# A change to a kernel

A Trainium2 kernel in raw Bass. Each change is traced through the code before it is run; then its result is given, and at the end why.

## The inputs

From the reference program:

~~~python
D_MODEL = 1024
BATCH = 1
SEQ = 256
DEPTH = 2
DEC_BATCH = 8
DEC_SEQ = 16
PAST_LEN = 256
CHUNK = 64
N_HEADS = 16
HEAD_DIM = D_MODEL // N_HEADS
D_FF = 2816
CONV_K = 31
N_A = DEPTH // 2
N_B = DEPTH - N_A
N_SUB = 3
ALPHA = float((2 * DEPTH) ** 0.25)
BETA = float((8 * DEPTH) ** -0.25)
Q_BLOCK = 128
LN_EPS = 1e-5
kernel_name = 'yoco_conformer_fox_stream_step'
_drawn_inputs = setup_inputs
def setup_inputs(seed: int = 0) -> dict:
    key = jax.random.key(seed)
    ks = jax.random.split(key, 40)
    n = lambda i, shape, s: jax.random.normal(ks[i], shape, jnp.float32) * s
    D = D_MODEL
    return {
        'x_prompt': n(0, (BATCH, SEQ, D), 1.0),
        'x_sample': n(1, (DEC_BATCH, DEC_SEQ, D), 1.0),
        'cache_conv': n(2, (N_A, DEC_BATCH, CONV_K - 1, D), 0.5),
        'cache_k': n(3, (DEC_BATCH, PAST_LEN, N_HEADS, HEAD_DIM), 1.0),
        'cache_v': n(4, (DEC_BATCH, PAST_LEN, N_HEADS, HEAD_DIM), BETA),
        'cache_logf': jax.nn.log_sigmoid(3.0 + n(5, (DEC_BATCH, PAST_LEN, N_HEADS), 1.0)),
        'c_prompt': n(6, (BATCH, D), 1.0),
        'c_sample': n(7, (DEC_BATCH, D), 1.0),
        'w_ada': n(8, (DEPTH, D, N_SUB * 3 * D), 0.1 * D ** -0.5),
        'b_ada': n(9, (DEPTH, N_SUB * 3 * D), 0.01),
        'ln_g': 1.0 + n(10, (DEPTH, N_SUB, D), 0.01),
        'ln_b': n(11, (DEPTH, N_SUB, D), 0.01),
        'ffn_w_gate': n(12, (DEPTH, 2, D, D_FF), D ** -0.5),
        'ffn_w_up': n(13, (DEPTH, 2, D, D_FF), D ** -0.5),
        'ffn_w_down': n(14, (DEPTH, 2, D_FF, D), BETA * D_FF ** -0.5),
        'pw1_w': n(15, (N_A, D, 2 * D), D ** -0.5),
        'pw1_b': n(16, (N_A, 2 * D), 0.01),
        'dw_w': n(17, (N_A, CONV_K, D), CONV_K ** -0.5),
        'dw_b': n(18, (N_A, D), 0.01),
        'conv_ln_g': 1.0 + n(19, (N_A, D), 0.01),
        'conv_ln_b': n(20, (N_A, D), 0.01),
        'pw2_w': n(21, (N_A, D, D), BETA * D ** -0.5),
        'pw2_b': n(22, (N_A, D), 0.01),
        'w_ada_kv': n(23, (D, 2 * D), 0.1 * D ** -0.5),
        'b_ada_kv': n(24, (2 * D,), 0.01),
        'w_k': n(25, (D, D), D ** -0.5),
        'w_v': n(26, (D, D), BETA * D ** -0.5),
        'w_f': n(27, (D, N_HEADS), D ** -0.5),
        'b_f': jnp.linspace(1.0, 6.0, N_HEADS, dtype=jnp.float32) + n(28, (N_HEADS,), 0.01),
        'w_q': n(29, (N_B, D, D), D ** -0.5),
        'w_o': n(30, (N_B, D, D), BETA * D ** -0.5),
    }
def setup_inputs(seed=0):
    import zlib
    import numpy as np
    out = dict(_drawn_inputs(seed))
    spreads = {}
    factors = {'cache_logf': 8.0,
     'b_ada': 3.721,
     'pw1_b': 5.351,
     'dw_b': 8.0,
     'conv_ln_g': 8.0,
     'conv_ln_b': 8.0,
     'pw2_b': 7.823,
     'b_ada_kv': 3.964}
    for name, (base, spread) in spreads.items():
        noise = np.random.default_rng([zlib.crc32(name.encode()), seed]).standard_normal(out[name].shape)
        drawn = base * np.exp(spread * noise) if base else spread * noise
        out[name] = __import__('jax').numpy.asarray(drawn.astype(out[name].dtype))
    for name, factor in factors.items():
        out[name] = (out[name] * factor).astype(out[name].dtype)
    return out
~~~

## The kernel

This version passes the check below. Parts that the changes do not touch are left out, as marked.

~~~python
from contextlib import ExitStack
import numpy as np
import concourse.bass as bass
from concourse import mybir
F32 = mybir.dt.float32
F32R = mybir.dt.float32r
ALU = mybir.AluOpType
ACT = mybir.ActivationFunctionType
AX = mybir.AxisListType
P = 128
D = 1024
KT = D // P
SEQ = 256
DB, DS = 8, 16
T = SEQ + DB * DS
# ... lines 16 to 29 left out
RING = 4
# ... lines 31 to 37 left out
U_PW2 = U_PW1 + 2 * KT
U_FFN1 = U_PW2 + KT
# ... lines 40 to 42 left out
U_Q = U_FFN2 + FFN_UNITS
U_O = U_Q + KT
U_FFN3 = U_O + KT
N_UNITS = U_FFN3 + FFN_UNITS
V_L0, V_KV, V_L1, N_VEC = 0, 9, 11, 20
FIRST_CHUNKS = 8
BLOCKS = 2 * N_VEC - FIRST_CHUNKS // 2
FIRST = (0, 4, 1, 5, 2, 6, 3, 7)
PAR = {}
def _par(name, n):
    PAR[name] = (PAR["_end"][1], n)
    PAR["_end"] = (0, PAR["_end"][1] + n)
PAR["_end"] = (0, 0)
_par("ln_g", 7 * KT)
_par("ln_b", 7 * KT)
_par("cln_g", KT)
_par("cln_b", KT)
_par("b_ada", KT * N_VEC)
_par("pw1_b", 2 * KT)
_par("pw2_b", KT)
_par("dw_b", KT)
_par("b_f", 1)
N_PAR = PAR["_end"][1]
PARTS = ((0, 1), (1, 1), (2, 2), (4, 2), (6, 2))
C_ID, C_ONES, C_SELH, C_MP, C_MS, C_HEAD = 0, 128, 256, 512, 640, 656
N_CONST = 664
R_SELH, R_MP, R_MS, R_HEAD = (P + c - C_SELH for c in (C_SELH, C_MP, C_MS, C_HEAD))
N_ROUND = P + N_CONST - C_SELH
NCUM, NCS = DB * NK + SEQ, DB * NK
NCX = H * NCUM // P
JOBS = (("p", 0), ("p", 1), ("s", 0), ("p", 2), ("s", 1), ("p", 3), ("s", 2), ("p", 4), ("s", 3), ("p", 5), ("s", 4),
        ("p", 6), ("s", 5), ("p", 7), ("s", 6), ("s", 7))
NJ = len(JOBS)
AT = {job: n for n, job in enumerate(JOBS)}
RAW4 = ("raw0", "raw1", "raw0", "raw1")
GAP_A, GAP_B = ("raw0", "raw1", "H0", "H1"), ("H2", "L0", "L1", "L2")
# ... lines 79 to 85 stand in the diff
    for s, places in enumerate(PLACES):
        for kq, place in enumerate(places):
            before = seen.setdefault(place, [])
            uses.append((len(before), before[-1] if before else None))
            before.append(4 * s + kq)
    return uses
PIECE_USES = _piece_uses()
def build_program(nc, W, ADA0, ADA, par_d, con_d, x_d, c_d, conv_d, cw_d, kt_d, v_d, lf_d, wf_d,
                  y_o, kT_o, v_o, lf_o, conv_o, nc_d):
    with ExitStack() as ctx:
        place = [(nc.sbuf_base + 31) // 32 * 32]
        def at(name, shape, offset, dt=F32):
            return nc.alloc_sbuf_tensor_at(name, shape, dt, offset=offset)
        def sb(name, shape, dt=F32):
            n = int(np.prod(shape[1:])) * 4
            o = place[0]
            place[0] += (n + 31) // 32 * 32
            return at(name, shape, o, dt)
        def sem(name):
            return ctx.enter_context(nc.semaphore(name))
        xa = sb("xa", [P, KT, T])
        z = sb("z", [P, KT, T])
        hH = sb("hH", [P, KT, T], F32R)
        hL = sb("hL", [P, KT, T], F32R)
        raw = sb("raw", [P, RING, UNIT])
        wH = sb("wH", [P, RING, UNIT], F32R)
        wL = sb("wL", [P, RING, UNIT], F32R)
        araw = sb("araw", [P, 2, 2, 512])
        hid = place[0]
        hidH = sb("hidH", [P, FT, T], F32R)
        hidL = sb("hidL", [P, FT, T], F32R)
        BLK = KT * T * 4
        land = at("land", [P, FIRST_CHUNKS, 2, 4, 256], hid)
        h32 = at("h32", [P, KT, T], hid + 3 * BLK)
        uF = at("uF", [P, KT, UW], hid)
        taps4 = at("taps4", [P, 2, QUADS, P], hid + 4 * KT * UW)
# ... lines 122 to 132 left out
        hH_off = hH.manual_sbuf_range[0]
# ... lines 134 to 136 left out
        hL_off = hL.manual_sbuf_range[0]
# ... lines 138 to 201 left out
        bank = [ctx.enter_context(nc.psum_tensor(f"bank{i}", [P, 512], F32)) for i in range(8)]
# ... lines 203 to 213 left out
        piece_in = {p: sem(f"{p}_in") for p in ("raw0", "raw1", *GAP_B, *GAP_C, *GAP_E, *GAP_F, "H0", "H1", "D0", "D1")}
# ... lines 215 to 221 left out
            "sq_done", "sqs_done", "ys_done", "mean_ok", "var_ok"))
        ms_done, sd_done = sem("ms_done"), sem("sd_done")
        vr_done, rs_done, zc_done, zn_done = (sem(n) for n in (
            "vr_done", "rs_done", "zc_done", "zn_done"))
        mt_done, vt_done, m2_done, rc_done = (sem(n) for n in ("mt_done", "vt_done", "m2_done", "rc_done"))
        ab0_done, ab_done, hp_done, hs1_done, hs_done, hh_done, hl_done, xa_done = (sem(n) for n in (
            "ab0_done", "ab_done", "hp_done", "hs1_done", "hs_done", "hh_done", "hl_done", "xa_done"))
        sm_done = sem("sm_done")
        gm_done = sem("gm_done")
        ep1_done = sem("ep1_done")
        sg_done = [sem(f"sg_done{i}") for i in range(4)]
        prod = [sem(f"prod{i}") for i in range(4)]
        hidh = [sem(f"hidh{i}") for i in range(4)]
        hidl = [sem(f"hidl{i}") for i in range(4)]
        hist_ok, sig_done, u_done, cv_mm, convst_ok = (sem(n) for n in (
            "hist_ok", "sig_done", "u_done", "cv_mm", "convst_ok"))
        taps_in = [sem(f"taps_in{i}") for i in range(2)]
        u4_in = [sem(f"u4_in{i}") for i in range(3)]
        silu_done = sem("silu_done")
        kf_done, vs_done, f_mm, lf_chain, lfe_done, lfg_done, ncum_done, lfo_done = (sem(n) for n in (
            "kf_done", "vs_done", "f_mm", "lf_chain", "lfe_done", "lfg_done", "ncum_done", "lfo_done"))
        kv_out, nc_out, fin_out = sem("kv_out"), sem("nc_out"), sem("fin_out")
        nch_done, ncl_done, conr_done, ncp_in, ncs_in, ncr_done, ncx_in, ncx_out = (sem(n) for n in (
            "nch_done", "ncl_done", "conr_done", "ncp_in", "ncs_in", "ncr_done", "ncx_in", "ncx_out"))
        q_done, qp_done, qbd_done, nc_zero = (sem(n) for n in ("q_done", "qp_done", "qbd_done", "nc_zero"))
        ka_in, va_in, kn_in = sem("ka_in"), sem("va_in"), sem("kn_in")
        sk_in, sv_in = ([sem(f"{n}{i}") for i in range(2)] for n in ("sk_in", "sv_in"))
        turn_mm, turned = sem("turn_mm"), sem("turned")
        s_mm, nm_done, p_done, ri_done, pn_done, t_mm, pt_done, pv_mm, pv_free = (sem(n) for n in (
            "s_mm", "nm_done", "p_done", "ri_done", "pn_done", "t_mm", "pt_done", "pv_mm", "pv_free"))
        y_done = sem("y_done")
        GATE_VEC = [V_L0 + 2, V_L0 + 5, V_L0 + 8, V_L1 + 2, V_L1 + 5, V_L1 + 8]
        MODS = [(-1, 0, V_L0, False), (0, 1, V_L0 + 3, False), (2, 2, V_L0 + 6, False),
                (3, 3, V_KV, True), (3, 3, V_L1, False), (4, 4, V_L1 + 3, False), (5, 5, V_L1 + 6, False)]
        M_S0, M_S1, M_PW2, M_S2, M_KV, M_S3, M_S4, M_O, M_S5 = range(9)
        FFN_M = [M_S0, M_S2, M_S3, M_S5]
# ... lines 258 to 266 stand in the diff
            return P * (1 + half) if kind == "p" else NK
        def buffer(n, half):
            return 2 * (n % 2) + half
        def window(ap, q):
            return (ap[:, q:q + SEQ],
                    ap[:, HIST + SEQ:UROW].rearrange("p (b t) -> p b t", b=DB)[:, :, q:q + DS])
        def over_tokens(ap, k):
            return ap.unsqueeze(3).to_broadcast([P, k, DB, DS])
        def piece_tile(place):
            if place in GAP_C:
                return gap_c[int(place[-1])][:]
            return piece_at[place[:-1]][:, int(place[-1])]
        def eaten(q):
            return 2 + q + 1
        def last_in(places, s):
            return eaten(max(4 * b + kq for b in s for kq in range(4) if PLACES[b][kq][0] in places))
        def shifted_rows(queue, d, t):
            for g in range(4):
                queue.dma_start(u4[32 * t:32 * t + 32, d % 3, g, 0:UR], uF[32 * g:32 * g + 32, d, t:t + UR])\
                    .then_inc(u4_in[d % 3], 16)
        block = ctx.enter_context(nc.Block())
        @block.sync
        def _(sp):
            def w_unit(n, slot, wait=True):
                if wait:
                    sp.wait_ge(w_lo, n - (RING - 1))
                sp.dma_start(raw[:, slot, :], W[n]).then_inc(w_in[slot], 16)
            def w_units(n, count, wait=True):
                for j in range(count):
                    w_unit(n + j, j % RING, wait)
            def piece(s, kq):
                place, before = PLACES[s][kq], PIECE_USES[4 * s + kq][1]
                if before is not None and place[:3] == "raw":
                    sp.wait_ge(a_mm, eaten(before))
                sp.dma_start(piece_tile(place), ADA[4 * s + kq]).then_inc(piece_in[place], 16)
            def loop_piece(s, kq):
                sp.wait_ge(a_mm, 4 * s + kq + 1)
                sp.dma_start(araw[:, kq % 2], ADA[4 * s + kq]).then_inc(piece_in[RAW4[kq]], 16)
            def ffn(fi):
                u, (s, n_up, n_down) = FFN_U[fi], FFN_ADA[fi]
# ... lines 307 to 330 left out
                gap = FFN_GAP[fi]
                for m in range(24):
# ... lines 333 to 336 left out
                    elif late == 0 and t == 2 * n_down:
                        piece(gap[0], 0)
                        piece(gap[0], 1)
                    if m == 9:
                        sp.wait_ge(w_used, u + 44)
                    if 10 <= m < 12:
                        piece(gap[0], m - 8)
                    elif 12 <= m < 16:
                        piece(gap[1], m - 12)
                    w_unit(u + 48 + m, m % RING)
                sp.wait_ge(w_used, u + FFN_UNITS)
                for kq in range(4):
                    piece(gap[2], kq)
# ... lines 350 to 377 left out
            piece(B_CONV, 0)
            piece(B_CONV, 1)
            for i in range(4):
# ... lines 381 to 384 left out
                if i == 2:
                    piece(B_CONV, 2)
                    piece(B_CONV, 3)
                elif i == 3:
                    piece(B_CONV_GAP[0], 0)
                    piece(B_CONV_GAP[0], 1)
                    piece(B_CONV_GAP[2], 0)
            conv_tile(KT - 1)
            sp.wait_ge(w_used, U_PW2)
            for s, kq in ((0, 2), (0, 3), (1, 0), (1, 1), (1, 2), (1, 3)):
                piece(B_CONV_GAP[s], kq)
            sp.wait_ge(cv_mm, KT - 1)
            for kq in range(1, 4):
                piece(B_CONV_GAP[2], kq)
            w_units(U_PW2 + RING, RING)
            sp.wait_ge(convst_ok, 1)
            sp.dma_start(conv_o, conv_st[:]).then_inc(conv_out, 16)
            sp.wait_ge(a_mm, last_in("C", B_CONV_GAP))
            for kq in range(4):
                piece(B_PW2_GAP[0], kq)
            for kq in range(4):
                piece(B_PW2_GAP[1], kq)
            sp.wait_ge(conv_out, 16)
            for kq in range(4):
                piece(B_PW2_GAP[2], kq)
            ffn(1)
            sp.wait_ge(a_mm, last_in("H", FFN_GAP[1]))
# ... lines 412 to 423 left out
            ffn(2)
            w_units(U_Q + RING, RING)
            def stream_k(b):
                sp.dma_start(KTb[:, b % 2], kt_d[b]).then_inc(sk_in[b % 2], 16)
            def stream_v(b):
                sp.dma_start(Vb[:, b % 2], v_d[b].rearrange("(t p) n -> p t n", p=P)).then_inc(sv_in[b % 2], 16)
            def new_v(b):
                sp.dma_start(Vn[:, b % 2], v_o[SEQ + DS * b:SEQ + DS * b + DS, :]).then_inc(sv_in[b % 2], 16)
            sp.wait_ge(kv_out, 32)
            sp.dma_start(KA[:], kT_o[:, :, 0:SEQ]).then_inc(ka_in, 16)
            sp.dma_start(VA[:], v_o[0:SEQ, :].rearrange("(t p) n -> p t n", p=P)).then_inc(va_in, 16)
            sp.wait_ge(a_mm, last_in("rE", FFN_GAP[2]))
            sp.dma_start(Kn[:], kT_o[:, :, SEQ:T]).then_inc(kn_in, 16)
            sp.wait_ge(ncx_out, 32)
            sp.wait_ge(nc_zero, 1)
            sp.dma_start(ncR[0:H, NCS:].rearrange("p (h s) -> p h s", h=2),
                         nc_d[0:2, :, NCS:].rearrange("a (k h) s -> (a k) h s", h=2)).then_inc(ncp_in, 16)
            sp.wait_ge(nc_zero, 2)
            sp.dma_start(ncR[0:2 * H, 0:NCS], nc_d[0:2, :, 0:NCS].rearrange("a h n -> (a h) n")).then_inc(ncs_in, 16)
            sp.wait_ge(hl_done, 8 * M_S4 + 8)
            stream_k(0)
            stream_v(0)
            stream_k(1)
            stream_v(1)
            w_units(U_O, RING)
            sp.wait_ge(w_used, U_O)
            new_v(0)
            new_v(1)
            for b in range(2, DB):
                sp.wait_ge(s_mm, 2 * AT["s", b - 2] + 2)
                stream_k(b)
                sp.wait_ge(pv_mm, AT["s", b - 2] + 1)
                stream_v(b)
                new_v(b)
            w_units(U_O + RING, RING)
            sp.wait_ge(s_mm, 2 * NJ)
# ... lines 460 to 466 stand in the diff
                sp.wait_ge(y_done, g + 1)
                sp.dma_start(y_o[:, 2 * g:2 * g + 2], z[:, 2 * g:2 * g + 2]).then_inc(fin_out, 16)
            sp.wait_ge(fin_out, 64)
            sp.wait_ge(conv_out, 16)
        @block.gpsimd
        def _(pool):
            g = nc.gpsimd
            g.memset(qbd[:], 0.0).then_inc(init_pool, 1)
            def center(n, q):
                pool.wait_ge(cs_done, n + 1)
                if q == 2:
                    pool.wait_ge(xa_done, KT * (n + (n == 0)))
                if q == 0:
                    g.tensor_tensor(z[:, 0, :], z[:, 0, :], cS[:], ALU.subtract).then_inc(y0_done, 1)
                else:
                    ks = slice(2 * q, 2 * q + 2)
                    g.tensor_tensor(xa[:, ks, :], xa[:, ks, :], cS[:].unsqueeze(1).to_broadcast([P, 2, T]),
                                    ALU.subtract).then_inc(xcp_done, 1)
            def add_tile(n, k):
                pool.wait_ge(z_ready, 2 + KT * n + k + 1)
                if k == 2:
                    g.tensor_tensor(zs[:], z[:, 1, :], z[:, 2, :], ALU.add).then_inc(ys_done, 1)
                elif k > 2:
                    pool.wait_ge(ys_done, 5 * n + k - 2)
                    g.tensor_tensor(zs[:], zs[:], z[:, k, :], ALU.add).then_inc(ys_done, 1)
            def add_square(n, k):
                pool.wait_ge(sq_done, KT * n + k + 1)
                if k == 1:
                    g.tensor_tensor(sqs[:], sqb[:, 0], sqb[:, 1], ALU.add).then_inc(sqs_done, 1)
                else:
                    pool.wait_ge(sqs_done, 6 * n + k - 1)
                    g.tensor_tensor(sqs[:], sqs[:], sqb[:, k % 2], ALU.add).then_inc(sqs_done, 1)
            def sums(n):
                for q in (0, 2, 3):
                    center(n, q)
# ... lines 502 to 591 left out
        def _(act):
# ... lines 593 to 600 left out
            def shift(n):
                act.wait_ge(c_mm, n + 1)
                a.activation(cS[:], MEAN[:, 0:T], ACT.Copy, scale=float(KT)).then_inc(cs_done, 1)
            def square(n, k):
                if k == 0:
                    act.wait_ge(y0_done, n + 1)
                else:
                    act.wait_ge(z_ready, 2 + KT * n + k + 1)
                if k >= 2:
                    act.wait_ge(sqs_done, 6 * n + max(1, k - 2))
                a.activation(sqb[:, k % 2], z[:, k, :], ACT.Square).then_inc(sq_done, 1)
# ... lines 612 to 618 left out
            def split_h(m, mi, src, dst):
                if mi:
                    act.wait_ge(ab_done, mi)
                if mi in (1, 5):
                    act.wait_ge(a_mm, last_in("H", FFN_GAP[mi // 2]))
# ... lines 624 to 641 left out
            def ffn(fi):
# ... lines 643 to 653 left out
                n_ln = FFN_LN[fi]
# ... lines 655 to 657 left out
                for dd in range(KT):
                    for j in range(3):
# ... lines 660 to 662 left out
                        if j == 1 and dd > 1:
                            square(n_ln, dd - 1)
                    if dd == 0:
                        shift(n_ln)
                    elif dd == 1:
                        square(n_ln, 0)
                square(n_ln, KT - 1)
                mean_square(n_ln, (ACT.Sigmoid, None, None, None)[fi])
# ... lines 671 to 673 left out
            act.wait_ge(con_in, 32)
            a.activation(conR[:, 0:P], ident, ACT.Copy)
            a.activation(conR[:, P:N_ROUND], conS[:], ACT.Copy).then_inc(conr_done, 1)
            split_h(M_S0, 0, h32, hH)
            ffn(0)
            split_h(M_S1, 1, h32, hH)
            act.wait_ge(hl_done, 8 * M_S1 + 8)
            for d in range(KT):
                j, n = d % 2, U_PW1 + 2 * d
                if d == 3:
                    shift(1)
                act.wait_ge(w_used, n + 2)
                act.wait_ge(u_done, d + 1)
                a.activation(sg[:, j, :], bank[2 * j + 1][:, 0:T], ACT.Sigmoid,
                             bias=pcol("pw1_b", KT + d)).then_inc(sig_done, 1)
                refill(n + RING, 2 * j)
                refill(n + RING + 1, 2 * j + 1)
                act.wait_ge(u_done, 2 + d + 1)
                if d > 2:
                    act.wait_ge(cv_mm, d - 2)
                for t in range(2, 4):
                    shifted_rows(act, d, t)
                if d > 2:
                    square(1, d - 3)
            square(1, KT - 3)
            square(1, KT - 2)
            square(1, KT - 1)
            a.preload_act_table(ACT.Sqrt)
            mean_square(1, ACT.Silu)
            act.wait_ge(a_mm, last_in("H", B_CONV_GAP))
            for k0, nk in PARTS:
                act.wait_ge(zn_done, KT * 1 + k0 + nk)
                for k in range(k0, k0 + nk):
                    a.activation(h32[:, k, :], z[:, k, :], ACT.Silu, bias=pcol("cln_b", k),
                                 scale=pcol("cln_g", k)).then_inc(silu_done, 1)
                act.wait_ge(silu_done, k0 + nk)
# ... lines 710 to 720 stand in the diff
            projected(U_PW2, 2)
            split_h(M_S2, 2, h32, hH)
            act.wait_ge(conv_out, 16)
            ffn(1)
            split_h(M_KV, 3, kv32, kvH)
            for i in range(2):
                if i == 1:
                    act.wait_ge(lf_chain, 1)
                    a.activation(lf_e[:], lf_e[:], ACT.Exp, scale=-1.0).then_inc(lfe_done, 1)
                    act.wait_ge(lfe_done, 1)
                    a.activation(lf_g[:], lf_e[:], ACT.Ln, bias=1.0).then_inc(lfg_done, 1)
                for j in range(RING):
                    n = U_K + RING * i + j
                    act.wait_ge(w_used, n + 1)
                    a.activation(kF[:, RING * i + j, :], bank[j][:, 0:T], ACT.Copy).then_inc(kf_done, 1)
                    refill(n + RING, j)
            act.wait_ge(nc_out, 16)
            split_h(M_S3, 4, kv32, hH)
            for half in range(2):
                for j in range(RING):
                    n = U_V + RING * half + j
                    refill(n + RING, j)
                for t in range(3):
                    a.activation(vS[:, t, half * 512:(half + 1) * 512], bank[3 * half + t][:, :], ACT.Copy)\
                        .then_inc(vs_done, 1)
            act.wait_ge(ncx_in, 16)
            a.activation(ncXH[:], ncX[:], ACT.Copy).then_inc(nch_done, 1)
            act.wait_ge(kv_out, 32)
            ffn(2)
            split_h(M_S4, 5, h32, hH)
            def query(k):
                act.wait_ge(w_used, U_Q + k + 1)
                a.activation(q32[:, k, :], bank[k if k < RING else 7 - k % 2][:, 0:T], ACT.Copy, scale=HD ** -0.5)                    .then_inc(q_done, 1)
            def soft(n):
                kind, i = JOBS[n]
                for half in range(2):
# ... lines 757 to 777 left out
            for n in range(NJ + 1):
# ... lines 779 to 787 left out
                if 0 <= n - 4 < RING:
                    refill(U_O + n - 4, n - 4)
            act.wait_ge(turned, DB)
            for k0, nk in PARTS:
                if k0 == 4:
                    act.wait_ge(pv_free, NJ)
                a.activation(hH[:, k0:k0 + nk, :], z[:, k0:k0 + nk, :], ACT.Copy).then_inc(hh_done, nk)
            projected(U_O, 5)
            split_h(M_S5, 6, h32, hH)
# ... lines 797 to 804 left out
        def _(dve):
# ... lines 806 to 837 left out
            def normalise(n, h=None, gap=(), second=bank[5]):
# ... lines 839 to 869 left out
                if h:
                    if gap:
                        dve.wait_ge(a_mm, last_in("HL", gap) if any(PLACES[s][1][0] in "HL" for s in gap) else 2)
# ... lines 873 to 884 left out
                for s, out in zip(gap, (ADB, second, MEAN)):
                    modulation(s, out)
            def prepare_first(pair):
# ... lines 888 to 891 left out
                shift, scale = mods[:, 2 * pair:2 * pair + 2, :], mods[:, KT + 2 * pair:KT + 2 * pair + 2, :]
# ... lines 893 to 896 left out
                v.tensor_tensor(Bm[:, 0, ks], Bm[:, 0, ks], shift, ALU.add).then_inc(ab0_done, 1)
            def prepare(mi):
                _, e, vec, _ = MODS[mi]
                dve.wait_ge(a_mod, 1 + 2 * (vec + 2) - FIRST_CHUNKS // 2)
                shift, scale = mods[:, KT * vec:KT * vec + KT, :], mods[:, KT * vec + KT:KT * vec + 2 * KT, :]
# ... lines 902 to 905 left out
                v.tensor_tensor(Bm[:, mi % 2], Bm[:, mi % 2], shift, ALU.add).then_inc(ab_done, 1)
# ... lines 907 to 948 left out
            def ffn(fi):
                u, (s, n_up, n_down) = FFN_U[fi], FFN_ADA[fi]
                r, n_ln = FFN_SUB[fi], FFN_LN[fi]
# ... lines 952 to 974 left out
                for dd in range(KT):
# ... lines 976 to 979 left out
                    if dd == 1:
                        center(n_ln, 1, 1)
                        center(n_ln, 2, 2)
# ... lines 983 to 992 left out
                normalise(n_ln, NEXT_H[r], FFN_GAP[fi])
            PREP = {0: [1], 1: [2], 2: [3, 4], 3: [5], 4: [6], 5: []}
            NEXT_H = {0: (M_S1, h32, hH, hL), 1: (M_S2, h32, hH, hL), 2: (M_KV, kv32, kvH, kvL),
                      3: (M_S4, h32, hH, hL), 4: (M_S5, h32, hH, hL), 5: None}
# ... lines 997 to 1008 left out
            for pair in range(KT // 2):
                prepare_first(pair)
                for k0, nk in PARTS:
                    if k0 // 2 == pair:
                        rest(M_S0, h32, hH, hL, k0, nk)
# ... lines 1014 to 1041 left out
            modulation(B_CONV)
            conv_out_tile(KT - 1)
            normalise(1, (M_PW2, h32, hH, hL), B_CONV_GAP, bank[3])
            def projected(u, r, n_ln, with_bias, gap):
                gate(r)
                dve.wait_ge(xa_done, KT * (r + 1))
                for d in range(KT):
                    if d == 1:
                        center(n_ln, 1, 1)
                    if d == KT - 1:
                        for mi in PREP[r]:
                            prepare(mi)
                    dve.wait_ge(w_used, u + d + 1)
                    add_residual(r, d, bank[d % RING], d % 2, bias=pcol("pw2_b", d) if with_bias else None)
                    refill(u + RING + d, d % RING)
                    if d == 1:
                        center(n_ln, 2, 2)
                normalise(n_ln, NEXT_H[r], gap)
            projected(U_PW2, 1, 2, True, B_PW2_GAP)
# ... lines 1061 to 1082 left out
            rest_h(M_S3, kv32, hH, hL)
# ... lines 1084 to 1124 left out
                dve.wait_ge(turn_mm, b + 1)
                for hh in range(2):
                    rows = slice(HD * hh, HD * hh + HD)
                    src = bank[7][rows, 0:2 * P].rearrange("p (k c) -> p k c", k=KT)
                    op = v.tensor_copy(z[rows, :, SEQ + DS * b:SEQ + DS * b + DS], src[:, :, DS * hh:DS * hh + DS])
                op.then_inc(turned, 1)
            v.memset(ncR[:, NCS:], 0.0).then_inc(nc_zero, 1)
            v.memset(ncR[:, 0:NCS], 0.0).then_inc(nc_zero, 1)
            for n in range(U_Q + RING, U_O):
                refill(n, n % RING)
            dve.wait_ge(xa_done, 5 * KT)
            for n in range(NJ + 3):
                if n < NJ:
                    row_max(n)
                if 2 <= n < NJ + 2:
                    out(n - 2)
                if n < NJ:
                    norm(n)
                if 0 <= n - 4 < RING:
                    refill(U_O + n - 4, n - 4)
                if n >= 3 and JOBS[n - 3][0] == "s":
                    out_stream(n - 3)
            rest_h(M_O, z, hH, hL)
            projected(U_O, 4, 5, False, B_O_GAP)
            ffn(3)
        @block.tensor
        def _(pe):
            mm = nc.tensor.matmul
            def tile_w(ring, slot, k):
                return ring[:, slot, k * P:(k + 1) * P]
            def unit(n, slot, out, movH, movL, k0=0, nk=8, start=True, stop=True, ready=None):
                pe.wait_ge(w_lo, n + 1)
                for k in range(nk):
                    if ready is not None and k % 2 == 0:
                        pe.wait_ge(hl_done, KT * ready + k + 2)
                    for q, (w, m) in enumerate(((wH, movH), (wH, movL), (wL, movH))):
# ... lines 1161 to 1167 stand in the diff
                                start=k == 0 and q == 0, stop=k == KT - 1 and q == 2)
                    return op
                for k in range(KT - 2):
                    if k in before:
                        before[k]()
                    if k < 2:
# ... lines 1174 to 1185 stand in the diff
                for j in range(4):
                    op = mm(out[32 * j:32 * j + 32, 0:cols], cact[:, k, :], tile[:, cols * j:cols * j + cols],
                            start=start, stop=stop)
                return op
            def ada_piece(kq, tile, bank=ADB):
                for kk in range(2):
                    op = four_blocks(bank, P, tile[:, kk], 2 * kq + kk, kq + kk == 0, kq + kk == 4)
                op.then_inc(a_mm, 1)
            def body_piece(s, kq):
                if kq == 0:
                    pe.wait_ge(a_tv, s + 1)
                pe.wait_ge(piece_in[RAW4[kq]], 16 * PIECE_USES[4 * s + kq][0] + 16)
                ada_piece(kq, araw[:, kq % 2])
            def loop_piece(s, s0, kq):
                if kq == 0:
                    pe.wait_ge(a_tv, s + 1)
                pe.wait_ge(piece_in[RAW4[kq]], 32 * (s - s0) + 16 * PIECE_USES[4 * s0 + kq][0] + 16)
                ada_piece(kq, araw[:, kq % 2])
            def gap_block(n, s, place, second=bank[5]):
                out = (ADB, second, MEAN)[place]
                if place == 0:
                    pe.wait_ge(a_tv, s + 1)
                elif place == 2:
                    pe.wait_ge(ms_done, n + 1)
                for kq, where in enumerate(PLACES[s]):
                    pe.wait_ge(piece_in[where], 16 * PIECE_USES[4 * s + kq][0] + 16)
                    ada_piece(kq, piece_tile(where), out)
            def shift(n):
                pe.wait_ge(z_ready, 2 + KT * n + 1)
                mm(MEAN[:, 0:T], ones, z[:, 0, :], start=True, stop=True).then_inc(c_mm, 1)
            def stats(n, gap=(), second=bank[5]):
                pe.wait_ge(ys_done, 5 * (n + 1))
                mm(MEAN[:, 0:T], ones, zs[:], start=True, stop=False)
                pe.wait_ge(sqs_done, 6 * (n + 1))
                mm(VAR[:, 0:T], ones, sqs[:], start=True, stop=False)
                pe.wait_ge(z_ready, 2 + KT * (n + 1))
# ... lines 1222 to 1224 left out
                for place, s in enumerate(gap):
                    gap_block(n, s, place, second)
            def ffn(fi):
                u, (s, n_up, n_down) = FFN_U[fi], FFN_ADA[fi]
                m = FFN_M[fi]
                def gate_up(i, block=None, half=0):
                    for j in range(2):
                        f, n = 2 * i + j, u + 4 * i + 2 * j
                        pe.wait_ge(prod[fi], f + 1)
                        unit(n, 2 * j, bank[2 * j][:, 0:T], hH, hL)
                        unit(n + 1, 2 * j + 1, bank[2 * j + 1][:, 0:T], hH, hL)
# ... lines 1236 to 1238 left out
                lead(u, hH, hL, m, {0: first_two_pairs, 2: lambda: first_pair(2),
# ... lines 1240 to 1247 left out
                for dd in range(KT):
                    pe.wait_ge(z_ready, KT * FFN_LN[fi] + dd + 1)
                    for j, (k0, nk) in enumerate(DOWN_K):
                        n = u + 2 * FT + 3 * dd + j
                        pe.wait_ge(hidl[fi], k0 + nk)
                        unit(n, (3 * dd + j) % RING, bank[4 + dd % 2][:, 0:T], hidH, hidL, k0, nk,
# ... lines 1254 to 1257 left out
                        if j == 0 and dd == 1:
                            shift(FFN_LN[fi])
                stats(FFN_LN[fi], FFN_GAP[fi])
# ... lines 1261 to 1270 left out
                    op.then_inc(a0_mm, 1)
            def first_two_pairs():
                first_pair(0)
                first_pair(1)
            ffn(0)
            def taps(d):
                s, out = d % 2, bank[4 + d % 2]
                pe.wait_ge(taps_in[s], 16 * (d // 2) + 16)
                pe.wait_ge(u4_in[d % 3], 256 * (d // 3) + 256)
                pe.wait_ge(z_ready, 2 + KT + d - 1)
                for part in range(2):
                    for q in range(QUADS):
                        for g in range(4):
                            rows = slice(32 * g, 32 * g + 32)
                            src = window(u4[:, d % 3, g], 4 * q)[part]
                            acc = out[rows, 0:SEQ] if part == 0 else \
                                out[rows, SEQ:T].rearrange("p (b t) -> p b t", b=DB)
                            op = mm(acc, taps4[:, s, q, rows], src, start=q == 0, stop=q == QUADS - 1)
                op.then_inc(cv_mm, 1)
            for d in range(KT):
                j, n = d % 2, U_PW1 + 2 * d
                if d == 0:
                    lead(U_PW1, hH, hL, M_S1)
                elif d > 1:
                    pe.wait_ge(u_done, d + 1)
                    unit(n, 2 * j, bank[2 * j][:, 0:T], hH, hL)
                    if d == 3:
                        shift(1)
                    unit(n + 1, 2 * j + 1, bank[2 * j + 1][:, 0:T], hH, hL)
                if d in (4, 6):
                    body_piece(B_CONV, d - 4)
                    body_piece(B_CONV, d - 3)
                if d > 1:
                    taps(d - 2)
            taps(KT - 2)
            taps(KT - 1)
# ... lines 1307 to 1321 stand in the diff
            pe.wait_ge(a_tv, FFN_GAP[1][2] + 2)
            for k in range(KT):
                op = mm(bank[6][0:H, 0:T], wf[:, k, :], kv32[:, k, :], start=k == 0, stop=k == KT - 1)
            op.then_inc(f_mm, 1)
            for j in range(RING):
                pe.wait_ge(kf_done, j + 1)
                unit(U_K + RING + j, j, bank[j][:, 0:T], kvH, kvL)
            for half in range(2):
                if half == 0:
                    pe.wait_ge(kf_done, KT)
                for j in range(RING):
                    n = U_V + RING * half + j
                    pe.wait_ge(w_lo, n + 1)
                    for t in range(3):
                        tok = slice(P * t, P * t + P)
                        for kk in range(2):
                            k = 2 * j + kk
                            for q, (h, w) in enumerate(((kvH, wH), (kvH, wL), (kvL, wH))):
                                op = mm(bank[3 * half + t][:, :], h[:, k, tok],
                                        w[:, j, 512 * kk:512 * kk + 512],
                                        start=k == 0 and q == 0, stop=k == KT - 1 and q == 2)
                    op.then_inc(w_used, 1)
            pe.wait_ge(vs_done, 4)
            ffn(2)
            lead(U_Q, hH, hL, M_S4)
            pe.wait_ge(a_tv, FFN_GAP[2][2] + 2)
            pe.wait_ge(conr_done, 1)
            def scores(n):
                kind, i = JOBS[n]
                s = i % 2
                if n == 0:
                    pe.wait_ge(ka_in, 16)
                    pe.wait_ge(ncr_done, 1)
                if n < 2:
                    pe.wait_ge(q_done, 2 * n + 2)
                if kind == "p":
# ... lines 1358 to 1410 left out
                            for t in range(1 + half):
                                c0 = (hh * (1 + half) + t) * P
                                op = mm(bank[6][rows, cols], VA[:, t, P * i + HD * hh:P * i + HD * hh + HD],
                                        turned_p[:, half, c0:c0 + P], start=t == 0, stop=t == half)
                    else:
                        for t in range(3):
                            rr = P if t < 2 else DS
                            for kk in range(4):
                                pair = slice(P * (4 * half + kk), P * (4 * half + kk) + P)
                                V = Vb[:, s, t, pair] if t < 2 else Vn[:, s, pair]
                                c0 = t * P + 32 * kk
                                op = mm(bank[6][32 * kk:32 * kk + 32, cols], turned_p[0:rr, half, c0:c0 + 32], V,
                                        start=t == 0, stop=t == 2)
                op.then_inc(pv_mm, 1)
            def turn(n):
                _, b = JOBS[n]
                pe.wait_ge(pv_free, n + 1)
                pe.wait_ge(turned, b)
                for half in range(2):
                    op = nc.tensor.transpose(bank[7][:, P * half:P * half + P], om[:, half, :], ident)
                op.then_inc(turn_mm, 1)
            def query(k):
                if k > RING + 1:
                    pe.wait_ge(q_done, k - 1)
                unit(U_Q + k, k % RING, bank[7 - k % 2][:, 0:T], hH, hL)
            query(RING)
            query(RING + 1)
            for n in range(NJ + 3):
                if n < NJ:
                    scores(n)
                if n >= 3 and JOBS[n - 3][0] == "s":
                    turn(n - 3)
                if 2 <= n < NJ + 2:
                    values(n - 2)
                if 1 <= n <= NJ:
                    transposes(n - 1)
# ... lines 1447 to 1453 stand in the diff
    return w.reshape(k, P, n, P).transpose(2, 1, 0, 3)
def _cols(a):
    return np.ascontiguousarray(a.reshape(-1, P).T)
def _weight_stream(i):
    W = np.zeros((N_UNITS, P, UNIT), np.float32)
    def ffn(u, l, j):
        gu = W[u:u + 2 * FT].reshape(FT, 2, P, KT, P)
        gu[:, 0] = _tiles(i["ffn_w_gate"][l, j])
        gu[:, 1] = _tiles(i["ffn_w_up"][l, j])
        down = _tiles(i["ffn_w_down"][l, j])
        for q, (k0, nk) in enumerate(DOWN_K):
            W[u + 2 * FT + q:u + FFN_UNITS:3, :, 0:nk * P] = down[:, :, k0:k0 + nk].reshape(KT, P, nk * P)
    def square(u, w):
        W[u:u + KT] = _tiles(w).reshape(KT, P, UNIT)
    ffn(U_FFN0, 0, 0)
    pw1 = _tiles(i["pw1_w"][0]).reshape(2, KT, P, UNIT)
    W[U_PW1:U_PW2:2], W[U_PW1 + 1:U_PW2:2] = pw1[0], pw1[1]
    square(U_PW2, i["pw2_w"][0])
    ffn(U_FFN1, 0, 1)
    square(U_K, i["w_k"])
    W[U_V:U_V + KT] = i["w_v"].reshape(4, 2, P, 2, 512).transpose(3, 0, 2, 1, 4).reshape(KT, P, UNIT)
    ffn(U_FFN2, 1, 0)
    square(U_Q, i["w_q"][0])
    square(U_O, i["w_o"][0])
    ffn(U_FFN3, 1, 1)
    return W
def _tap_blocks(w):
    taps = np.zeros((4 * QUADS, D), np.float32)
    taps[:CK] = w
    cw = np.zeros((KT, 4, 32, QUADS, 4, 32), np.float32)
    c = np.arange(32)
    cw[:, :, c, :, :, c] = taps.reshape(QUADS, 4, KT, 4, 32).transpose(4, 2, 1, 0, 3)
    return cw.reshape(KT, P, QUADS * P)
def _constants():
    con = np.zeros((P, N_CONST), np.float32)
    r = np.arange(P)
# ... lines 1490 to 1498 left out
def kernel(**inputs):
# ... lines 1500 to 1517 left out
    n0 = 256 * FIRST_CHUNKS
    ada0 = ada[:, 0:n0].reshape(2, 4, P, FIRST_CHUNKS, 2, 4, 32).transpose(3, 0, 2, 1, 5, 4, 6)
    ada1 = ada[:, n0:].reshape(4, 2, P, BLOCKS, 4, 4, 32).transpose(3, 0, 2, 1, 5, 4, 6)
# ... lines 1521 to 1552 left out
~~~

## The check

Each version is built for the chip and then run in the instruction-level simulator with its race detector on. The run must end, and the outputs must be finite and agree with the reference within bounds. A version can fail by a data race, a semaphore race, a deadlock, NaN or inf, wrong values, a read of memory that it has not written, or a refusal by the build. The simulator fills memory that was never written with NaN and refuses most reads of bytes that still belong to an earlier tile.

## Change 1, to the kernel above

~~~diff
--- before.py
+++ after.py
@@ -79,7 +79,7 @@
 GAP_C = ("C0", "C1", "C2", "C3")
 GAP_E, GAP_D, GAP_F = ("E0", "E1", "E2", "E3"), ("raw0", "raw1", "D0", "D1"), ("D2", "D3", "D4", "D5")
 PLACES = (6 * [RAW4] + [GAP_A, GAP_B, GAP_E] + [RAW4] + [GAP_A, GAP_B, GAP_C] + [GAP_D, GAP_F, GAP_E]
-          + 6 * [RAW4] + [GAP_A, GAP_B, GAP_E] + 6 * [RAW4] + [GAP_A, GAP_B, GAP_E] + [GAP_D, GAP_F])
+          + 6 * [RAW4] + [GAP_A, GAP_B, GAP_E] + 5 * [RAW4] + [GAP_A, GAP_B, GAP_E] + [GAP_D, GAP_F, GAP_E])
 assert len(PLACES) == BLOCKS
 def _piece_uses():
     seen, uses = {}, []
@@ -258,9 +258,9 @@
         FFN_U = [U_FFN0, U_FFN1, U_FFN2, U_FFN3]
         FFN_LN = [0, 3, 4, 6]
         FFN_SUB = [0, 2, 3, 5]
-        FFN_ADA = [(0, 5, 1), (16, 5, 1), (25, 5, 1), (36, 0, 0)]
-        FFN_GAP = [(6, 7, 8), (22, 23, 24), (31, 32, 33), ()]
-        B_CONV, B_CONV_GAP, B_PW2_GAP, B_O_GAP = 9, (10, 11, 12), (13, 14, 15), (34, 35)
+        FFN_ADA = [(0, 5, 1), (16, 5, 1), (25, 5, 0), (36, 0, 0)]
+        FFN_GAP = [(6, 7, 8), (22, 23, 24), (30, 31, 32), ()]
+        B_CONV, B_CONV_GAP, B_PW2_GAP, B_O_GAP = 9, (10, 11, 12), (13, 14, 15), (33, 34, 35)
         def streams(ap):
             return ap.rearrange("p k (b t) -> p k b t", b=DB)
         def width(kind, half):
@@ -460,7 +460,7 @@
             piece(B_O_GAP[0], 0)
             piece(B_O_GAP[0], 1)
             sp.wait_ge(pv_free, NJ)
-            for s, kq in ((0, 2), (0, 3), (1, 0), (1, 1), (1, 2), (1, 3)):
+            for s, kq in ((0, 2), (0, 3), (1, 0), (1, 1), (1, 2), (1, 3), (2, 0), (2, 1), (2, 2), (2, 3)):
                 piece(B_O_GAP[s], kq)
             ffn(3)
             for g in range(4):
@@ -710,11 +710,12 @@
                 a.activation(hH[:, k0:k0 + nk, :], h32[:, k0:k0 + nk, :], ACT.Copy).then_inc(hh_done, nk)
             def projected(u, n_ln):
                 for d in range(KT):
+                    if d > 1:
+                        square(n_ln, d - 1)
                     refill(u + RING + d, d % RING)
-                    if d == 0:
+                    if d == 1:
                         shift(n_ln)
-                    else:
-                        square(n_ln, d - 1)
+                        square(n_ln, 0)
                 a.preload_act_table(ACT.Sqrt)
                 square(n_ln, KT - 1)
                 mean_square(n_ln, ACT.Silu)
@@ -1161,7 +1162,7 @@
                         op = mm(out, tile_w(w, slot, k), m[:, k0 + k, :],
                                 start=start and k == 0 and q == 0, stop=stop and k == nk - 1 and q == 2)
                 op.then_inc(w_used, 1)
-            def lead(n0, movH, movL, ready, before={}):
+            def lead(n0, movH, movL, ready, before={}, units=RING):
                 def three(j, k):
                     for q, (w, m) in enumerate(((wH, movH), (wH, movL), (wL, movH))):
                         op = mm(bank[j][:, 0:T], tile_w(w, j, k), m[:, k, :],
@@ -1174,12 +1175,12 @@
                         pe.wait_ge(hl_done, KT * ready + k + 1)
                     elif k % 2 == 0:
                         pe.wait_ge(hl_done, KT * ready + k + 2)
-                    for j in range(RING):
+                    for j in range(units):
                         if k == 0:
                             pe.wait_ge(w_lo, n0 + j + 1)
                         three(j, k)
                 pe.wait_ge(hl_done, KT * ready + KT)
-                for j in range(RING):
+                for j in range(units):
                     three(j, KT - 2)
                     three(j, KT - 1).then_inc(w_used, 1)
             def four_blocks(out, cols, tile, k, start, stop):
@@ -1307,15 +1308,16 @@
             pe.wait_ge(u_done, 2 + KT)
             stats(1, B_CONV_GAP, bank[3])
             pe.wait_ge(u_done, 2 + KT)
-            def projected(u, n_ln, m, gap):
-                for d in range(KT):
+            def projected(u, n_ln, m, gap, together):
+                lead(u, hH, hL, m, units=together)
+                for d in range(together, KT):
+                    if d == max(2, together):
+                        shift(n_ln)
                     if d >= RING:
                         pe.wait_ge(z_ready, 2 + KT * n_ln + d - RING + 1)
-                    unit(u + d, d % RING, bank[d % RING][:, 0:T], hH, hL, ready=m if d == 0 else None)
-                    if d == 1:
-                        shift(n_ln)
+                    unit(u + d, d % RING, bank[d % RING][:, 0:T], hH, hL)
                 stats(n_ln, gap)
-            projected(U_PW2, 2, M_PW2, B_PW2_GAP)
+            projected(U_PW2, 2, M_PW2, B_PW2_GAP, 3)
             ffn(1)
             lead(U_K, kvH, kvL, M_KV)
             pe.wait_ge(wf_in, 16)
@@ -1447,7 +1449,7 @@
                 if n == 0:
                     query(RING + 2)
                     query(RING + 3)
-            projected(U_O, 5, M_O, B_O_GAP)
+            projected(U_O, 5, M_O, B_O_GAP, 2)
             ffn(3)
 def _tiles(w):
     k, n = w.shape[0] // P, w.shape[1] // P
~~~

### Trace

1. The hunks, in order.
- `PLACES`: the last long run of RAW4 falls from 6 blocks to 5, and GAP_E is appended at the end.
- Index constants: `FFN_ADA[2]` becomes `(25, 5, 0)`, `FFN_GAP[2]` becomes `(30, 31, 32)`, and `B_O_GAP` becomes `(33, 34, 35)`.
- sync queue: four more pieces, of block 35, go to E0 to E3 after `pv_free` reaches NJ.
- ACT `projected`: `shift` and `square(n_ln, 0)` move to d = 1; `square(n_ln, d - 1)` now comes before the refill.
- PE `lead`: a new parameter `units`.
- PE `projected`: starts with `lead` over `together` units (3 for U_PW2, 2 for U_O), and `shift` moves to d = max(2, together).
- The two calls of PE `projected` pass the new argument.

2. Block count. The new list is 6 + 3 + 1 + 3 + 3 + 6 + 3 + 5 + 3 + 3 = 36. BLOCKS = 2*20 - 4 = 36, so the assert holds. The numbering is: 0–5 loop, 6–8 gap, 9 conv, 10–12, 13–15, 16–21 loop, 22–24, 25–29 loop, 30–32 (A, B, E), 33–35 (D, F, E). These agree with the new tuples.

3. Which modulation vector does each block make? Host side, `n0 = 256 * FIRST_CHUNKS` = 2048 columns, that is vectors 0 and 1; the remaining blocks take 4*4*32 = 512 columns each. Vector v ≥ 2 is therefore blocks 2(v-2) and 2(v-2)+1. Vector 17 is blocks 30 and 31, vector 18 is 32 and 33, vector 19 is 34 and 35.

4. Who consumes them, and when? DVE `prepare(mi)` runs `dve.wait_ge(a_mod, 1 + 2 * (vec + 2) - FIRST_CHUNKS // 2)`, then reads the shift and scale of vectors vec and vec+1 from `mods`. The counting of `a_mod` is in a left-out line, so it is calibrated from the schedule:
- `ffn(0)`, r = 0: `PREP[0]` = [1], vec 3, wait 1 + 10 - 4 = 7. Blocks 0–5 (5 + 1) come before it: 1 + 6 = 7.
- `projected(U_PW2)`, r = 1: mi 2, vec 6, wait 13. Blocks 0–12 come before it, more than the 12 needed.
- `ffn(1)`, r = 2: mi 4, vec V_L1 = 11, wait 23. Blocks 0–21 come before it: 1 + 22 = 23.
The reading of one base increment and one per block fits, and it matches the data mapping of step 3.

5. `ffn(2)` after the change: r = 3, `PREP[3]` = [5], vec 14, wait 1 + 32 - 4 = 29, blocks 0–27. The loop now covers 25–29, giving 1 + 30 = 31. Taking a block away from the down phase leaves this consumer satisfied.

6. `projected(U_O, 4, 5, False, B_O_GAP)` on DVE: r = 4, `PREP[4]` = [6], and MODS[6] is `(5, 5, V_L1 + 6, False)`, vec 17. The wait is 1 + 2*19 - 4 = 35, meaning blocks 0–33. Before the change block 33 was the last of `FFN_GAP[2]`, so 35 was reached at the end of `ffn(2)`. After it, `ffn(2)` ends with block 32, and the count stands at 1 + 33 = 34.

7. Can block 33 arrive before that wait? On DVE, the wait sits in `if d == KT - 1: for mi in PREP[r]: prepare(mi)`, before `add_residual` of d = 7. The modulation of block 33 is called from `normalise(n_ln, NEXT_H[r], gap)`, in the statement `for s, out in zip(gap, (ADB, second, MEAN)): modulation(s, out)`, which follows the whole loop. DVE issues its own stream in order, as the Trainium skill's PSUM page states (its queue is strict FIFO), so the later modulation cannot pass the earlier wait.

8. Could some other engine or hidden line produce block 33 early? The product for block 33 is made on PE by `gap_block`, called from `stats(n_ln, gap)`. There, `pe.wait_ge(z_ready, 2 + KT * (n + 1))` comes before the gap loop; with n = 5 it wants 2 + 48 = 50, all eight residual tiles. `ys_done` 30 wants them as well, because POOL `add_tile` waits on `z_ready` up to k = 7. Tile 7 comes from DVE `add_residual` at d = 7, which stands behind the `prepare(6)` wait. The cycle is DVE wait `a_mod` 35 → `modulation(33)` → PE block 33 → `z_ready` 50 → DVE `add_residual` d = 7 → the same DVE wait. DVE lines 1084 to 1124 are partly left out, but no line there could use block 33 before PE has made it.

9. Does the wait being slack change the result? Even if `a_mod` counted otherwise, the scale half in block 33 would not yet be in `mods` at that read. The calibration in step 4 is tight at 7 and 23, so the hang is what the lines support.

10. PE `lead` for U_PW2: units 0–2 go to banks 0–2, with `w_lo` waits n0 + 1 to n0 + 3. The waits on `hl_done` are KT*ready + 1, + 2, then pairs, then + 8, and each unit gives one `w_used`. Unit 3 follows with `shift` before it, waiting on `z_ready` 2 + 8*2 + 1 = 19, which DVE reaches at d = 0 after `w_used` U_PW2 + 1. No cycle arises: DVE at d = 1 calls `center`, fed by ACT `shift` at d = 1, fed by `c_mm`. Of the units, ACT refills 4 and 5 before it need only 0 and 1 used.

11. ACT order: d = 1 does shift, square 0; d = 2 does square 1 before refill 6; the tail does square 7. All eight squares occur once. `square(n, 1)` waits on `z_ready` for tile 1, which needs only the centring on DVE. It closes.

12. The new E pieces: E0–E3 are loaded after `pv_free` NJ. What shares those bytes in the attention part stands in left-out lines, and so does the definition of `t` and `late`, which the case n_down = 0 needs. Neither can be decided here, and both matter less than the cycle, since `piece` for block 35 does not supply block 33 to DVE.

13. Weighing: the ring change on PE and ACT holds. Moving block 33 into the gap after the output projection puts it behind a consumer on the same in-order engine. `prepare(6)` wants 35 while 34 is available, on every schedule. The forecast is that the run stops at the output projection, with DVE waiting on `a_mod` and PE on `z_ready`.

Verdict before the run: it deadlocks (chance of passing: 4 in 100).

### Result

The version deadlocked.

~~~text
DeadlockException: Deadlock detected!
simulate(): machine quiescent with 16 timeline(s) still parked — deadlock:
  Core 0: DVE waits for an instruction of its own.
  The program has branches, so an instruction said to be still to come may never run.
  Core 0: DVE is stuck at I-5157 (TensorScalarPtr, kernel.py:905): a_mod (Sem150) is 34 and must be >= 35. DVE I-5214 (TensorTensor, kernel.py:823) would add 1, but comes 40 instructions after this wait, on the same engine; 2 more instructions would add to it.
  Core 0: PL is stuck at I-1706 (EventSemaphore, just before kernel.py:519): ab_done (Sem176) is 5 and must be >= 6. DVE I-5161 (TensorTensor, kernel.py:907) would add 1, but comes 2 instructions after I-5157, where DVE is stuck.
  Core 0: SP is stuck at I-1072 (DMACopy, kernel.py:293): w_lo (Sem121) is 263 and must be >= 264. DVE I-5169 (TensorTensor, kernel.py:815) would add 1, but comes 7 instructions after I-5157, where DVE is stuck; 28 more instructions would add to it.
  Core 0: PE is stuck at I-12037 (Matmult, kernel.py:1223): z_ready (S
~~~

## Trying a fix

Steps 6 to 8 found this fault: DVE I-5157 in `prepare(6)` sees `a_mod` 34, needs 35, and I-5214 follows it. The down phase has to make block 33 again, so the block schedule goes back; the `lead`, `shift` and `square` hunks stay. The PE line is cut.

~~~diff
--- before.py
+++ after.py
@@ -80,5 +80,5 @@
 GAP_E, GAP_D, GAP_F = ("E0", "E1", "E2", "E3"), ("raw0", "raw1", "D0", "D1"), ("D2", "D3", "D4", "D5")
 PLACES = (6 * [RAW4] + [GAP_A, GAP_B, GAP_E] + [RAW4] + [GAP_A, GAP_B, GAP_C] + [GAP_D, GAP_F, GAP_E]
-          + 6 * [RAW4] + [GAP_A, GAP_B, GAP_E] + 5 * [RAW4] + [GAP_A, GAP_B, GAP_E] + [GAP_D, GAP_F, GAP_E])
+          + 6 * [RAW4] + [GAP_A, GAP_B, GAP_E] + 6 * [RAW4] + [GAP_A, GAP_B, GAP_E] + [GAP_D, GAP_F])
 assert len(PLACES) == BLOCKS
 def _piece_uses():
@@ -259,7 +259,7 @@
         FFN_LN = [0, 3, 4, 6]
         FFN_SUB = [0, 2, 3, 5]
-        FFN_ADA = [(0, 5, 1), (16, 5, 1), (25, 5, 0), (36, 0, 0)]
-        FFN_GAP = [(6, 7, 8), (22, 23, 24), (30, 31, 32), ()]
-        B_CONV, B_CONV_GAP, B_PW2_GAP, B_O_GAP = 9, (10, 11, 12), (13, 14, 15), (33, 34, 35)
+        FFN_ADA = [(0, 5, 1), (16, 5, 1), (25, 5, 1), (36, 0, 0)]
+        FFN_GAP = [(6, 7, 8), (22, 23, 24), (31, 32, 33), ()]
+        B_CONV, B_CONV_GAP, B_PW2_GAP, B_O_GAP = 9, (10, 11, 12), (13, 14, 15), (34, 35)
         def streams(ap):
             return ap.rearrange("p k (b t) -> p k b t", b=DB)
@@ -461,5 +461,5 @@
             piece(B_O_GAP[0], 1)
             sp.wait_ge(pv_free, NJ)
-            for s, kq in ((0, 2), (0, 3), (1, 0), (1, 1), (1, 2), (1, 3), (2, 0), (2, 1), (2, 2), (2, 3)):
+            for s, kq in ((0, 2), (0, 3), (1, 0), (1, 1), (1, 2), (1, 3)):
                 piece(B_O_GAP[s], kq)
             ffn(3)
~~~

With 31, 32 and 33 in `FFN_GAP[2]`, `a_mod` reaches 35 before `projected(U_O, 4, 5, False, B_O_GAP)` starts, so `prepare(6)` passes. The block total stays 36 and all piece places are those of the passing kernel. What remains new is `lead` over 3 and 2 units, the later `shift`, and on ACT `square` before the refill; the failed run already got through all of them up to the last residual tile. A race or wrong value hidden behind the stop is the remaining risk, and a small one. Chance of passing: 93 in 100.

The patched version passed the check.

The patch cures the fault, shown in the simulator and not on a chip. It gives up the added block in the gap after the output projection. The run tested all hunks together, so it proves neither the kept `lead` nor the moved `shift` and `square` alone. The try says "The down phase has to make block 33 again", which is false: `FFN_ADA[2]` gives that phase block 30, and block 33 belongs to `FFN_GAP[2]`.

## Why change 1 failed

The deciding rule is that a wait which cannot reach its count without an increment that follows it on the same in-order engine is never met. It comes from the code and the message; the PSUM page of the Trainium skill gives VectorE a strict FIFO queue. Before the change, `FFN_GAP[2]` ended with block 33, which protected the unchanged `prepare`. A chip would hang as well, by that rule; not run.

The trace in hindsight. The forecast was right, and steps 6, 7 and 8 decided it. Some side claims are false, and none carries the forecast. In step 8, `ys_done` 30 does not want tile 7: `add_tile` counts from k = 2 and `stats` waits for `5 * (n + 1)`, so five per norm end at k = 6, and the message shows PE held at `z_ready`, past that wait. In step 1, `square(n_ln, 0)` stood at d = 1 before the change too; only `shift` moved there. Step 4 inferred the counting of `a_mod` from left-out lines, and the message bears it out. Step 5 rested on the unprinted loop of `ffn(2)`, and step 11's centring claim on unprinted DVE lines. The word "only" in that claim also leaves out the printed `dve.wait_ge(w_used, u + d + 1)`, which stands before the residual of tile 1; no cycle follows, because `lead` has already finished unit 1. The patched version keeps the PE and ACT edits of steps 10 and 11, and the simulator accepts them together. Step 12's doubt about E0 to E3 after `pv_free` is not settled by the patched version, since it drops those pieces. Its `n_down` of 0 for `ffn(2)` is gone there too, so only the failing run, which got beyond that phase, speaks for it.

To carry over. When a change moves a block of work to a later gap, recompute every semaphore count that its consumers wait for, and check that no such wait needs the moved increment while that increment stands behind it, later on the same in-order engine or through a chain of waits on other engines.
